# A change to a kernel

A Trainium2 kernel in raw Bass. Each change is traced through the code before it is run; then its result is given, and at the end why.

## The inputs

From the reference program:

~~~python
D_MODEL = 1024
BATCH = 1
SEQ = 512
DEPTH = 2
HEAD_DIM = 64
N_EVEN = (DEPTH + 1) // 2
N_ODD = DEPTH // 2
NORM_EPS = 1e-6
D_FF = ((8 * D_MODEL // 3 + 255) // 256) * 256
POOL_WINDOWS = (2, 4, 8, 16)
POOL_GROUPS = len(POOL_WINDOWS)
POOL_WIDTH = D_MODEL // 4
POOL_GC = POOL_WIDTH // POOL_GROUPS
ATTN_Q_HEADS = (3 * D_MODEL // 4) // HEAD_DIM
ATTN_KV_HEADS = ATTN_Q_HEADS // 3
GQA_GROUP = ATTN_Q_HEADS // ATTN_KV_HEADS
WINDOW = 128
ATTN_BLOCK = 128
ROPE_THETA = 10000.0
EVEN_IN = POOL_WIDTH + (ATTN_Q_HEADS + 2 * ATTN_KV_HEADS) * HEAD_DIM
EVEN_MIX = POOL_WIDTH + ATTN_Q_HEADS * HEAD_DIM
CONV_CH = D_MODEL // 2
CONV_K = 31
SSM_INNER = D_MODEL
SSM_HEAD_DIM = 64
SSM_HEADS = SSM_INNER // SSM_HEAD_DIM
SSM_GROUPS = 4
SSM_STATE = 128
SSM_CONV = 4
SSM_CHUNK = 128
SSM_XBC = SSM_INNER + 2 * SSM_GROUPS * SSM_STATE
ODD_IN = 2 * CONV_CH + SSM_INNER + SSM_XBC + 2 * SSM_HEADS
ODD_MIX = CONV_CH + SSM_INNER
GRID_W = 64
Q_BLOCK = 128
EPS = 1e-6
def setup_inputs(seed=0):
    out = dict(first_inputs(seed))
    for name, value in second_inputs(seed + 1).items():
        if name != "x":
            out[name + "_2"] = value
    return out
def setup_inputs(seed=0):
    import zlib
    import numpy as np
    out = dict(_drawn_inputs(seed))
    spreads = {}
    factors = {'ev_sink': 8.0,
     'cv_ln_b': 4.383,
     'ssm_conv_b': 2.782,
     'q_norm_g_2': 7.412,
     'k_norm_g_2': 7.501,
     'q_a_norm_g_2': 5.779}
    for name, (base, spread) in spreads.items():
        noise = np.random.default_rng([zlib.crc32(name.encode()), seed]).standard_normal(out[name].shape)
        drawn = base * np.exp(spread * noise) if base else spread * noise
        out[name] = jnp.asarray(drawn.astype(out[name].dtype))
    for name, factor in factors.items():
        out[name] = (out[name] * factor).astype(out[name].dtype)
    return out
~~~

## The kernel

This version passes the check below. Parts that the changes do not touch are left out, as marked.

~~~python
from contextlib import ExitStack
import concourse.bass as bass
import numpy as np
from concourse import mybir
P = 128
S = 512
D = 1024
KD = D // P
F = 2816
NF = F // P
EPS = 1e-6
RING = 6
# ... lines 13 to 18 left out
OPEN, WHOLE = 3, 2
FIRST = OPEN + WHOLE
SUM_K, FACTOR_K = 0, 4
DOWN = (8, 8, 6)
ACCS = 5
STAT, SPREAD = 5, 6
# ... lines 25 to 28 left out
HD = 64
NEG = -1e30
POOL_W, Q_HEADS, KV_HEADS = 256, 12, 4
EVEN_PAIRS = [(0, 3), (1, 4), (2, 5), (6, 9), (7, 10), (8, 11)]
# ... lines 33 to 39 stand in the diff
ODD_LINS = 2 * CONV_T + 16 + 1 + 8
LOG_TERMS = 7
QR, KR = 3, 2
RAWS = 5
QK = 96
# ... lines 45 to 50 left out
        self.blocks = 0
        self.tiles = 0
        self.hidden = 0
        self.sums = 0
        self.squares = 0
# ... lines 56 to 62 left out
    def at(self, name):
        return self.marks.get(name, 0)
    def copy(self):
        k = Counts()
        k.blocks, k.tiles, k.hidden, k.sums, k.squares = self.blocks, self.tiles, self.hidden, self.sums, self.squares
# ... lines 68 to 71 left out
    def add(self, name, n):
        self.marks[name] = self.at(name) + n
# ... lines 74 to 80 left out
    def link(self, ins):
        self.eng.wait_ge(self.sem, self.step(ins))
def build(nc, t, stop=99):
    with ExitStack() as ctx:
# ... lines 85 to 88 left out
        def over(under, *tensors):
            with ExitStack() as same:
                return [same.enter_context(nc.sbuf_tensor(name, shape, dt)) for name, shape, dt in tensors]
# ... lines 92 to 94 left out
        xh = sb("xh", [P, KD, S], F32R)
        xl = sb("xl", [P, KD, S], F32R)
        w_raw, = over("w_lo", ("w_raw", [P, RING, 1024], F32))
        w_lo = sb("w_lo", [P, RING, 1024], F32R)
        w_hi = sb("w_hi", [P, RING, 1024], F32R)
        ident = sb("ident", [P, P])
        meancol = sb("meancol", [P, 6])
        gains = sb("gains", [P, 20, KD])
        stat = sb("stat", [P, 2, 48])
# ... lines 104 to 106 left out
        work = sb("work", [P, KD, S])
        sq = work[:, 6:8, :]
        factor = sqsum[:]
# ... lines 110 to 114 left out
        e_tab, e_wg, e_small, e_nsink, e_mask, e_ident, e_pw, e_u, e_a, e_qk, e_v, m_hi, m_lo = over(
# ... lines 116 to 125 left out
        o_tab, o_small, o_a, o_r, o_dt, o_nr, o_mask, identb, o_r3, o_part, o_pick, o_x, o_b, o_c, g_hi, g_lo, o_z, o_g, o_cv = over(
            "hh", *odd_fixed, ("g_hi", [P, CONV_T, S], F32R), ("g_lo", [P, CONV_T, S], F32R),
            ("o_z", [P, KD, S], F32), ("o_g", [P, CONV_T, S], F32), ("o_cv", [P, CONV_T, S], F32))
        o_cb, o_y = over("hh", *[(n + "_", s, d) for n, s, d in odd_fixed], ("o_cb", [P, 2, 4, S], F32),
                         ("o_y", [P, KD, S], F32))[-2:]
# ... lines 131 to 138 stand in the diff
            ("b_turned", [P, 2, S], F32), ("yb_hi", [P, 4, S], F32R), ("yb_lo", [P, 4, S], F32R),
            ("mm_hi", [P, KD, S], F32R), ("mm_lo", [P, KD, S], F32R))[2:]
        c_raw = over("hh", *[(n + "__", s, d) for n, s, d in tab2 + head2 + mid2], ("c_raw", [P, QR + KR, S], F32))[-1]
        hh2, hl2, y_b = over("hh", ("hh2", [P, NH, S], F32R), ("hl2", [P, NH, S], F32R), ("y_b", [P, KD, S], F32))
# ... lines 143 to 146 left out
        bank = [ctx.enter_context(nc.psum_tensor(f"bank{i}", [P, S], F32)) for i in range(8)]
# ... lines 148 to 151 left out
        blocks_done, acc_drained = sem("blocks_done"), sem("acc_drained")
        silu_done, hh_done, hl_done = sem("silu_done"), sem("hh_done"), sem("hl_done")
        y_squared, sum_used = sem("y_squared"), sem("sum_used")
        dve_step = sem("dve_step")
        x_ready, x_squared = sem("x_ready"), sem("x_squared")
        squares_added = sem("squares_added")
        squares_summed, std_ready = sem("squares_summed"), sem("std_ready")
# ... lines 159 to 163 left out
        side_done, raw_copied, rotated = sem("side_done"), sem("raw_copied"), sem("rotated")
        tables_loaded, odd_loaded = sem("tables_loaded"), sem("odd_loaded")
        pooled, pool_rounded, pool_split = sem("pooled"), sem("pool_rounded"), sem("pool_split")
        scores_ready, rowmax_ready, probs_ready = sem("scores_ready"), sem("rowmax_ready"), sem("probs_ready")
# ... lines 168 to 178 left out
        up_done, kr_copied, rstd2_ready, cn_ready = sem("up_done"), sem("kr_copied"), sem("rstd2_ready"), sem("cn_ready")
        gate_ready, merged, merged_rounded, merged_split = (sem(n) for n in ("gate_ready", "merged", "merged_rounded", "merged_split"))
        block = ctx.enter_context(nc.Block())
        def block_done(g):
            return g + 1
        def acc_free(n):
            return n + 1
        def drained(n):
            return ACCS + n + 1
# ... lines 188 to 203 left out
        def rest_block(pool, g):
            slot, width = g % RING, widths[g]
            pool.wait_ge(w_rounded, g + 1)
            for at in range(0, width, PIECE):
                part = slice(at, min(at + PIECE, width))
                ins = pool.tensor_tensor(w_lo[:, slot, part], w_raw[:, slot, part], w_hi[:, slot, part].bitcast(F32), ALU.subtract)
            ins.then_inc(w_rest, 1)
        def three(pe, out, slot, k, hi, lo, first, last):
            wh, wl = w_hi[:, slot, k * P:(k + 1) * P], w_lo[:, slot, k * P:(k + 1) * P]
# ... lines 213 to 215 left out
        def products(pe, out, slot, hi, lo, first, last):
            for k in range(len(hi)):
                mm = three(pe, out, slot, k, hi[k], lo[k], first and k == 0, last and k == len(hi) - 1)
            mm.then_inc(blocks_done, 1)
        def sum_squares(pe, src, first, mean=0, to=STAT):
            for n in range(4):
                mm = pe.matmul(bank[to][:, n:n + 1], src[:, n * P:(n + 1) * P], meancol[:, mean:mean + 1],
                               start=first and n == 0, stop=True, skip_group_check=True)
            mm.then_inc(squares_summed, 1)
# ... lines 225 to 232 stand in the diff
            act.activation(stat[:, 0, 0:4], bank[source][:, 0:4], ACT.Sqrt, bias=EPS).then_inc(std_ready, 1)
        def rstd(dve, c):
            dve.wait_ge(std_ready, c.at("std") + 1)
            dve.reciprocal(stat[:, 1, 0:4], stat[:, 0, 0:4]).then_inc(rstd_ready, 1)
            dve.wait_ge(spread_ready, c.norms + 1)
        def post_sums_pe(pe, e, h):
            pe.wait_ge(sum_used, 2 + e.sums)
            pe.wait_ge(y_squared, e.at("ysq") - 1 + h)
            for n in (2 * h, 2 * h + 1):
                tok = slice(n * P, (n + 1) * P)
                pe.matmul(bank[STAT][:, n:n + 1], sqsum[:, tok], meancol[:, 0:1], start=n == 0, stop=False,
                          skip_group_check=True)
                mm = pe.matmul(bank[STAT][:, n:n + 1], sq[:, 1, tok], meancol[:, 0:1], start=False, stop=True,
                               skip_group_check=True)
            mm.then_inc(squares_summed, 1)
# ... lines 248 to 255 stand in the diff
            act.activation(stat[:, 0, 2 * h:2 * h + 2], bank[STAT][:, 2 * h:2 * h + 2], ACT.Sqrt, bias=EPS)\
               .then_inc(std_ready, 1)
        def post_rstd_dve(dve, e, h):
            dve.wait_ge(std_ready, e.at("std") + 1 + h)
            dve.reciprocal(stat[:, 1, 2 * h:2 * h + 2], stat[:, 0, 2 * h:2 * h + 2]).then_inc(rstd_ready, 1)
# ... lines 261 to 356 left out
        def pre_act(act, e, gain, first, y=None):
# ... lines 358 to 384 left out
        def pre_pe(pe, e, first, late):
            B, T = e.blocks, e.tiles
# ... lines 387 to 509 left out
        def ffn_pe(pe, c, e):
            B, T = c.blocks, c.tiles
# ... lines 512 to 526 left out
        def ffn_act(act, c, e):
            B, T, H = c.blocks, c.tiles, c.hidden
# ... lines 529 to 538 left out
        def ffn_dve(dve, ch, c):
            B, T, H = c.blocks, c.tiles, c.hidden
# ... lines 541 to 562 left out
        def stream_sp(sp, g, arr, n, at=None, then=None):
# ... lines 564 to 570 left out
        def xs_of(hi, lo, n, first=0):
            return [hi[:, first + k, :] for k in range(n)], [lo[:, first + k, :] for k in range(n)]
        def take_block(pe, c):
            g = c.blocks
            pe.wait_ge(w_rest, g + 1)
            c.blocks += 1
            return g % RING
        def project(pe, c, tile, parts):
# ... lines 579 to 598 stand in the diff
            for m in range(first, KD - 1):
# ... lines 600 to 659 left out
        def attend_dve(dve, ch, c, units, turned):
            n = len(units)
            for s in range(n + BEHIND + 3):
                if s < n:
# ... lines 664 to 668 left out
                    ch.link(dve.reduce_max(r[:, 0:2], scores[g % 2][:, :, 0:u["keys"]], mybir.AxisListType.X))
                    if u["nsink"] is not None:
# ... lines 671 to 676 stand in the diff
                    u, g = units[s - 1], c.units + s - 1
                    r = red[:, g % 4, :]
                    dve.wait_ge(probs_ready, g + 1)
                    if u["nsink"] is not None:
                        ch.link(dve.tensor_tensor(r[:, 4:6], r[:, 4:6], r[:, 6:8], ALU.add))
                    dve.reciprocal(r[:, 8:10], r[:, 4:6]).then_inc(sums_inverted, 1)
# ... lines 683 to 687 left out
                    dve.tensor_copy(turned[g % 2][:, 1, 0:u["keys"]], bank[TURNED + 1][:, 0:u["keys"]]).then_inc(copied_b, 1)
# ... lines 689 to 692 left out
                    dve.tensor_tensor(u["lo"], bank[HEADS[hd % 2]][:], u["hi"].bitcast(F32), ALU.subtract)\
                       .then_inc(head_split, 1)
        def attend_act(act, c, units, turned):
            n = len(units)
            for s in range(n + BEHIND + 2):
# ... lines 698 to 704 left out
                if s < n:
                    u, g = units[s], c.units + s
                    r = red[:, g % 4, :]
                    act.wait_ge(rowmax_ready, g + 1)
                    if g >= 4:
                        act.wait_ge(turned_b, g - 3)
# ... lines 711 to 718 stand in the diff
                if 0 <= e < n and e % 4 == 3:
                    u, g, hd = units[e], c.units + e, c.heads + e // 4
                    act.wait_ge(attended, g + 1)
                    act.activation(u["hi"], bank[HEADS[hd % 2]][:], ACT.Copy).then_inc(head_rounded, 1)
# ... lines 723 to 727 left out
                pool.tensor_tensor(p, p, red[:, g % 4, 8:10].unsqueeze(2).broadcast_to([P, 2, u["keys"]]), ALU.mult)\
# ... lines 729 to 732 left out
        NB = S // P
        def even_units():
            units = []
            for j, pair in enumerate(EVEN_PAIRS):
                keys = pair[0] // 3 // 2
                for n in range(NB):
                    lo, hi = max(n - 1, 0), min(n + 1, NB - 1)
                    halves = (slice(0, HD), slice(HD, P))
# ... lines 741 to 752 stand in the diff
                    sp.wait_ge(blocks_done, block_done(c.blocks - 1))
# ... lines 754 to 757 left out
            stream_sp(sp, c.blocks + 12, t["ev_out"], 8)
# ... lines 759 to 765 stand in the diff
            out_end(c)
        def even_pe(pe, c, e):
            k = Counts()
            k.blocks = c.blocks + FIRST
# ... lines 770 to 779 stand in the diff
                    pe.wait_ge(tables_loaded, 48)
                    pe.matmul(out, e_tab[:, 2432:2560], raw[:, i % 4, :], start=True, stop=True).then_inc(side_done, 1)
                else:
                    pe.wait_ge(acc_drained, acc_free(tile))
# ... lines 784 to 789 left out
            B, T = c.blocks + 12, c.tiles + len(EVEN_ORDER)
# ... lines 791 to 825 left out
        def even_dve(dve, ch, c):
# ... lines 827 to 849 left out
            for n, (kind, i) in enumerate(EVEN_ORDER):
# ... lines 851 to 872 left out
                elif kind == "grp":
                    side += 1
                    dve.wait_ge(side_done, side)
                    dve.wait_ge(rotated, sum(k == "rot" for k, _ in EVEN_ORDER[:n]))
                    dve.tensor_scalar(tmp[:, i, :], src, e_small[:, i:i + 1], None, ALU.mult).then_inc(acc_drained, 1)
                    dve.wait_ge(pool_rounded, i + 1)
# ... lines 879 to 887 stand in the diff
            dve.wait_ge(rotated, 8)
            attend_dve(dve, ch, c, even_units(), even_turned)
            k = c.copy()
            k.tiles += len(EVEN_ORDER)
            out_dve(dve, ch, k, 1, c.blocks + 12, y)
        SIGN, BACK, MASK_F, MASK_B = 0, 1, 2, 2 + P
        CW, CB_, LG, LB, SW, SB, DS, NG, DTB, ALOG = 0, 124, 128, 132, 136, 200, 216, 224, 232, 233
        LAST = 2 * CONV_T + 25
# ... lines 896 to 955 left out
        def odd_pe(pe, c, e):
# ... lines 957 to 1030 left out
            B, T = c.blocks + ODD_LINS, T + 9
# ... lines 1032 to 1053 left out
        def odd_act(act, c):
            act.wait_ge(odd_loaded, 32)
            act.activation(o_a[:, 0:1], o_small[0:32, ALOG:ALOG + 1], ACT.Exp).then_inc(a_ready, 1)
            B, T = c.blocks, c.tiles
# ... lines 1058 to 1126 left out
        def odd_dve(dve, ch, c):
            B, T = c.blocks, c.tiles
# ... lines 1129 to 1288 left out
            k.add("std", 1)
            norm_dve(dve, k, o_x, lambda j: o_small[:, NG + j:NG + j + 1])
# ... lines 1291 to 1317 stand in the diff
        mix2_turned = [tmp, b_turned]
        def mix2_sp(sp, c, i):
            def tables():
                sp.wait_ge(blocks_done, block_done(c.blocks - 1))
                sp.dma_start(b_tab[:], t["tab_b"]).then_inc(tables_loaded, 16)
# ... lines 1323 to 1326 left out
            for b, n in enumerate(UP_HEADS):
                w = QR * QK
                load(sp, g + b, t["b_up"][i][:, 3 * b * w:(3 * b + n) * w])
            g += 3
            stream_sp(sp, g, t["b_kv"][i], 2)
            stream_sp(sp, g + 2, t["b_gates"][i], 3 * KD)
# ... lines 1333 to 1346 stand in the diff
            c.tiles += 4 * KD
            c.add("tables", 1)
# ... lines 1349 to 1384 stand in the diff
                        for half in range(many):
                            r = stat[:, 0, col + many * m + half:col + many * m + half + 1].to_broadcast([P, P // many])
                            rows = slice(half * HD, (half + 1) * HD) if many == 2 else slice(0, P)
                            mm = pe.matmul(out[rows, m * P:(m + 1) * P], r, ident[:], start=True, stop=True)
                    mm.then_inc(side_done, 1)
                elif kind == "rotkr":
                    pe.wait_ge(acc_drained, acc_free(tile))
                    pe.wait_ge(raw_copied, c.at("raw") + 1)
                    pe.wait_ge(tables_loaded, 48 + 32 * (c.at("tables") + 1))
                    pe.matmul(out[0:QK, :], b_tab[0:QK, ROT_B:ROT_B + QK], raw[0:QK, 0, :], start=True, stop=True)\
# ... lines 1395 to 1402 stand in the diff
                    pe.wait_ge(raw_copied, c.at("raw") + 1 + i + 1)
                    pe.matmul(out[0:QK, :], b_tab[0:QK, ROT_B:ROT_B + QK], raw[0:QK, (1 + i) % 2, :], start=True, stop=True)\
                      .then_inc(side_done, 1)
                elif kind == "up":
                    pe.wait_ge(acc_drained, acc_free(tile))
# ... lines 1408 to 1411 left out
                    for q in range(QR):
                        at = (i % 3 * QR + q) * QK
                        wh, wl = w_hi[:, up_slot, at:at + QK], w_lo[:, up_slot, at:at + QK]
# ... lines 1415 to 1418 left out
                elif kind == "kn":
# ... lines 1420 to 1422 left out
                    for q in range(KR):
                        at = (i * KR + q) * P
                        wh, wl = w_hi[:, kn_slot, at:at + P], w_lo[:, kn_slot, at:at + P]
                        pe.matmul(out, wh, c_hi[:, QR + q, :], start=q == 0, stop=False)
                        pe.matmul(out, wh, c_lo[:, QR + q, :], start=False, stop=False)
                        mm = pe.matmul(out, wl, c_hi[:, QR + q, :], start=False, stop=q == KR - 1)
                    mm.then_inc(blocks_done if i == 3 else up_done, 1)
                else:
# ... lines 1431 to 1451 stand in the diff
                k.tiles += 1
            attend_pe(pe, k, units, mix2_turned, {len(units) + BEHIND - 1: gate, len(units) + BEHIND: gate})
            for m in range(KD):
# ... lines 1455 to 1459 left out
                slot = take_block(pe, k)
                for q, (hi, lo) in enumerate(((ya_hi, ya_lo), (yb_hi, yb_lo))):
                    pe.wait_ge(acc_drained, acc_free(k.tiles))
                    out = bank[k.tiles % ACCS][:]
                    for j in range(4):
                        at = (4 * q + j) * P
                        wh, wl = w_hi[:, slot, at:at + P], w_lo[:, slot, at:at + P]
# ... lines 1467 to 1469 left out
                    if q:
                        mm.then_inc(blocks_done, 1)
                    k.tiles += 1
            pe.wait_ge(merged_split, KD * (c.at("tables") + 1))
            out_pe(pe, k, e, [xs_of(mm_hi, mm_lo, KD)])
# ... lines 1475 to 1498 stand in the diff
                        if q == (QR if i == RAWS else KR) - 1:
                            act.wait_ge(acc_drained, drained(T + n))
                        else:
                            act.wait_ge(cn_ready, (QR + KR - 2) * c.at("tables") + (q if i == RAWS else QR - 1 + q) + 1)
                        act.activation(c_hi[:, j, :], tmp[:, j % 2, :], ACT.Copy).then_inc(xh_ready, 1)
                elif kind == "up":
                    act.wait_ge(blocks_done if i % 3 == 2 or i == 7 else up_done, block_done(g - 1) if i % 3 == 2 or i == 7
# ... lines 1506 to 1517 stand in the diff
                    round_ahead(act, g)
                    g += 1
                    act.wait_ge(acc_drained, drained(T + 4 * m + q))
                    act.activation(work[:, q, :], work[:, q, :], ACT.Sigmoid,
                                   bias=b_small[:, 8 + KD * q + m:9 + KD * q + m]).then_inc(gate_ready, 1)
# ... lines 1523 to 1530 left out
        def mix2_dve(dve, ch, c):
            T, B, L = c.tiles, c.blocks, c.at("tables")
# ... lines 1533 to 1545 stand in the diff
                    dve.tensor_tensor(c_raw[:, i if kind == "cq" else QR + i, :], src[:], factor, ALU.mult)\
                       .then_inc(acc_drained, 1)
                elif kind == "kr":
# ... lines 1549 to 1561 stand in the diff
                    dve.wait_ge(side_done, side)
                    many = QR if i == RAWS else KR
                    for q in range(many):
                        j = q if i == RAWS else QR + q
# ... lines 1566 to 1574 left out
                elif kind == "rotkr":
                    side, rots = side + 1, rots + 1
                    dve.wait_ge(side_done, side)
                    dve.tensor_tensor(work[0:QK, 0, :], src[0:QK, :], b_tab[0:QK, SIN_B:SIN_B + S], ALU.mult).then_inc(acc_drained, 1)
                    dve.wait_ge(acc_drained, drained(T + n))
                    ch.link(dve.tensor_tensor(krot[0:QK, :], krot[0:QK, :], work[0:QK, 0, :], ALU.add))
                    dve.tensor_tensor(krot[0:QK, :], krot[0:QK, :], factor[0:QK, :], ALU.mult).then_inc(rotated, 1)
                elif kind == "rot":
                    side, rots = side + 1, rots + 1
# ... lines 1584 to 1590 stand in the diff
                    dve.tensor_tensor(b_q[0:QK, i, :], src[0:QK, :], b_tab[0:QK, COS_B:COS_B + S], ALU.mult).then_inc(acc_drained, 1)
                elif kind == "rotup":
                    side, rots = side + 1, rots + 1
                    dve.wait_ge(side_done, side)
                    dve.wait_ge(rotated, rots - 1)
# ... lines 1596 to 1598 left out
                elif kind == "kn":
# ... lines 1600 to 1603 left out
                    ch.link(dve.tensor_copy(b_k[0:HD, 2 * i, :], src[0:HD, :]))
                    dve.tensor_copy(b_k[0:HD, 2 * i + 1, :], src[HD:P, :]).then_inc(acc_drained, 1)
                elif kind == "vb":
                    if i == 3:
# ... lines 1608 to 1617 stand in the diff
                    dve.wait_ge(blocks_done, block_done(g + 3 * m + q))
                    dve.tensor_tensor(work[:, q, :], bank[(T + 4 * m + q) % ACCS][:], factor, ALU.mult).then_inc(acc_drained, 1)
                dve.wait_ge(gate_ready, 2 * (G + m) + 2)
                dve.wait_ge(blocks_done, block_done(g + 3 * m + 2))
# ... lines 1622 to 1659 left out
        def ffn2_act(act, c, e):
            B, T, H = c.blocks, c.tiles, c.hidden
# ... lines 1662 to 1679 left out
        def ffn2_dve(dve, ch, c):
            B, T, H = c.blocks, c.tiles, c.hidden
# ... lines 1682 to 1708 left out
        for kind, _ in PHASES:
# ... lines 1710 to 1846 left out
def tiles_of(w):
    K, N = w.shape
    return np.ascontiguousarray(w.reshape(K // P, P, N // P, P).transpose(2, 1, 0, 3).reshape(N // P, P, K))
# ... lines 1850 to 1869 left out
    row, col = np.repeat(np.arange(S // 64), 64).astype(f), np.tile(np.arange(64), S // 64).astype(f)
# ... lines 1871 to 1882 left out
def lay_out(a):
    r = {}
    r["x"] = np.ascontiguousarray(a["x"][0].T.reshape(KD, P, S).transpose(1, 0, 2))
    gate, up, down = a["ffn_w_gate"], a["ffn_w_up"], a["ffn_w_down"]
# ... lines 1887 to 1924 left out
    r["tab_odd"] = np.concatenate([np.where(back, -1, 1), back, np.where(l >= s, 0, NEG), np.where(l <= s, 0, NEG)],
                                  1).astype(np.float32)
    a_cols = np.concatenate([np.arange(HD) + HD * head for j in range(4) for head in (j, j + 4)])
    ins, ups, kvs, gates, outs, smalls, fup, fdown = ([] for _ in range(8))
    for i in range(2):
# ... lines 1930 to 1940 stand in the diff
        outs.append(tiles_of(a["w_o_2"][i]))
        smalls.append(np.concatenate([np.tile(a["q_norm_g_2"][i], 2)[:, None], np.tile(a["k_norm_g_2"][i], 2)[:, None],
# ... lines 1943 to 1962 left out
~~~

## The check

Each version is built for the chip and then run in the instruction-level simulator with its race detector on. The run must end, and the outputs must be finite and agree with the reference within bounds. A version can fail by a data race, a semaphore race, a deadlock, NaN or inf, wrong values, a read of memory that it has not written, or a refusal by the build. The simulator fills memory that was never written with NaN and refuses most reads of bytes that still belong to an earlier tile.

## Change 1, to the kernel above

~~~diff
--- before.py
+++ after.py
@@ -33,7 +33,7 @@
 EVEN_ORDER = [("lin", 0), ("lin", 1), ("lin", 2), ("lin", 3), ("lin", 4), ("rot", 2), ("rot", 3)]
 for _i in range(5, 10):
     EVEN_ORDER += [("lin", _i)] + ([("grp", (_i - 7) // 2)] if _i in (7, 9) else []) + [("rot", _i - 1)]
-EVEN_ORDER += [("val", 0), ("rot", 9), ("val", 1)]
+EVEN_ORDER += [("val", 0), ("rot", 9), ("val", 1), ("turn", 0), ("turn", 1)]
 CONV_K, CONV_T = 31, 4
 SSM_K = 4
 SH, SG, SN = 16, 4, 128
@@ -131,8 +131,8 @@
         o_sum, o_product = work[:, 4, :], work[:, 4:6, :]
         tab2 = [("b_tab", [P, 4 * S + 2 * P], F32), ("b_small", [P, 24], F32)]
         head2 = [("c_hi", [P, QR + KR, S], F32R), ("c_lo", [P, QR + KR, S], F32R)]
-        mid2 = [("b_qk", [P, RAWS, S], F32), ("b_va", [P, S], F32), ("krot", [P, S], F32), ("gap2", [P, S], F32)]
-        b_tab, b_small, c_hi, c_lo, b_qk, b_va, krot, _, b_q, b_k, b_vb = over(
+        mid2 = [("b_qk", [P, RAWS, S], F32), ("b_va", [P, S], F32), ("krot", [P, S], F32), ("b_rot", [P, P], F32), ("gap2", [P, S - P], F32)]
+        b_tab, b_small, c_hi, c_lo, b_qk, b_va, krot, b_rot, _, b_q, b_k, b_vb = over(
             "hh", *tab2, *head2, *mid2, ("b_q", [P, 8, S], F32), ("b_k", [P, 8, S], F32), ("b_vb", [P, 4, S], F32))
         (ya_hi, ya_lo, b_turned, yb_hi, yb_lo, mm_hi, mm_lo) = over(
             "hh", *[(n + "_", s, d) for n, s, d in tab2], ("ya_hi", [P, 4, S], F32R), ("ya_lo", [P, 4, S], F32R),
@@ -225,8 +225,7 @@
         def spread(pe, c, to=SPREAD):
             pe.wait_ge(rstd_ready, c.norms + 1)
             for n in range(4):
-                mm = pe.matmul(bank[to][:, n * P:(n + 1) * P], stat[:, 1, n:n + 1].to_broadcast([P, P]),
-                               ident[:], start=True, stop=True)
+                mm = pe.transpose(bank[to][:, n * P:(n + 1) * P], stat[:, 1, n:n + 1].to_broadcast([P, P]), ident[:])
             mm.then_inc(spread_ready, 1)
         def std(act, c, n, source=STAT):
             act.wait_ge(squares_summed, c.squares + n)
@@ -248,8 +247,8 @@
         def post_spread_pe(pe, e, h):
             pe.wait_ge(rstd_ready, e.norms + 1 + h)
             for n in (2 * h, 2 * h + 1):
-                mm = pe.matmul(bank[SPREAD + h][:, (n - 2 * h) * P:(n - 2 * h + 1) * P],
-                               stat[:, 1, n:n + 1].to_broadcast([P, P]), ident[:], start=True, stop=True)
+                mm = pe.transpose(bank[SPREAD + h][:, (n - 2 * h) * P:(n - 2 * h + 1) * P],
+                                  stat[:, 1, n:n + 1].to_broadcast([P, P]), ident[:])
             mm.then_inc(spread_ready, 1)
         def post_std_act(act, e, h):
             act.wait_ge(squares_summed, e.squares + 1 + h)
@@ -579,20 +578,6 @@
             pe.wait_ge(acc_drained, acc_free(tile))
             for b, (hi, lo) in enumerate(parts):
                 products(pe, bank[tile % ACCS][:], take_block(pe, c), hi, lo, b == 0, b == len(parts) - 1)
-        def project_values(pe, c, tile):
-            pe.wait_ge(acc_drained, acc_free(tile))
-            slot = take_block(pe, c)
-            for n in range(4):
-                out, tok = bank[tile % ACCS][:, n * P:(n + 1) * P], slice(n * P, (n + 1) * P)
-                for k in range(KD):
-                    wh, wl = w_hi[:, slot, k * P:(k + 1) * P], w_lo[:, slot, k * P:(k + 1) * P]
-                    pe.matmul(out, xh[:, k, tok], wh, start=k == 0, stop=False)
-                    pe.matmul(out, xh[:, k, tok], wl, start=False, stop=False)
-                    mm = pe.matmul(out, xl[:, k, tok], wh, start=False, stop=k == KD - 1)
-            mm.then_inc(blocks_done, 1)
-        def scale_values(dve, out, src):
-            dve.tensor_tensor(out.rearrange("p (n v) -> p n v", v=P), src.rearrange("p (n v) -> p n v", v=P),
-                              stat[:, 1, 0:4].unsqueeze(2).broadcast_to([P, 4, P]), ALU.mult).then_inc(acc_drained, 1)
         def y_begin(dve, ch):
             ch.link(dve.memset(sqsum[:], 0.0))
         def out_pe(pe, c, e, parts, first=0):
@@ -671,6 +656,9 @@
                         ch.link(dve.scalar_tensor_tensor(out=r[:, 2:4], in0=r[:, 0:2], scalar=-u["scale"], in1=u["nsink"],
                                                          op0=ALU.mult, op1=ALU.min))
                         dve.tensor_tensor(r[:, 6:8], r[:, 2:4], u["nsink"], ALU.subtract).then_inc(rowmax_ready, 1)
+                    elif u["col"] is not None:
+                        dve.tensor_tensor(r[:, 2:4], r[:, 0:2], stat[:, 1, 8 + u["col"]:10 + u["col"]], ALU.mult)\
+                           .then_inc(rowmax_ready, 1)
                     else:
                         dve.tensor_scalar(r[:, 2:4], r[:, 0:2], -u["scale"], None, ALU.mult).then_inc(rowmax_ready, 1)
                 if 0 <= s - 1 < n:
@@ -711,8 +699,9 @@
                     if u["nsink"] is not None:
                         act.activation(r[:, 6:8], r[:, 6:8], ACT.Exp)
                     for side in range(2):
+                        scale = u["scale"] if u["col"] is None else stat[:, 0, u["col"] + side:u["col"] + side + 1]
                         ins = act.activation(pbuf[:, g % 4, side, 0:u["keys"]], scores[g % 2][:, side, 0:u["keys"]], ACT.Exp,
-                                             bias=r[:, 2 + side:3 + side], scale=u["scale"],
+                                             bias=r[:, 2 + side:3 + side], scale=scale,
                                              accum_out=r[:, 4 + side:5 + side])
                     ins.then_inc(probs_ready, 1)
                 e = s - BEHIND - 1
@@ -741,12 +730,13 @@
                     units.append(dict(
                         q=[e_qk[half, 2 + j, n * P:(n + 1) * P] for half in halves],
                         k=[e_qk[half, keys, lo * P:(hi + 1) * P] for half in halves],
-                        keys=(hi - lo + 1) * P, scale=HD ** -0.5, n=n, nsink=e_nsink[:, j, :],
+                        keys=(hi - lo + 1) * P, scale=HD ** -0.5, col=None, n=n, nsink=e_nsink[:, j, :],
                         masks=[((m - lo) * P, mask) for m, mask in ((n - 1, 0), (n + 1, 1)) if lo <= m <= hi],
                         v=[[e_v[:, keys, m * P + half.start:m * P + half.stop] for m in range(lo, hi + 1)] for half in halves],
                         hi=m_hi[:, 2 + j, :], lo=m_lo[:, 2 + j, :]))
             return units
         even_turned = [tmp, e_u[:, :, 0:S]]
+        e_vt = work[:, 0:2, :]
         def even_sp(sp, c):
             def tables():
                 if c.blocks:
@@ -759,7 +749,7 @@
         def even_end(c):
             c.blocks += 20
             c.tiles += len(EVEN_ORDER)
-            c.add("side", 10)
+            c.add("side", 12)
             c.add("raw", 8)
             c.add("rotated", 8)
             attend_end(c, even_units())
@@ -770,10 +760,14 @@
             for n, (kind, i) in list(enumerate(EVEN_ORDER))[FIRST:]:
                 tile = c.tiles + n
                 out = bank[tile % ACCS][:]
-                if kind == "lin":
+                if kind in ("lin", "val"):
                     project(pe, k, tile, [xs_of(xh, xl, KD)])
-                elif kind == "val":
-                    project_values(pe, k, tile)
+                elif kind == "turn":
+                    pe.wait_ge(acc_drained, acc_free(tile))
+                    pe.wait_ge(acc_drained, drained(c.tiles + EVEN_ORDER.index(("val", i))))
+                    for m in range(4):
+                        mm = pe.transpose(out[:, m * P:(m + 1) * P], e_vt[:, i, m * P:(m + 1) * P], ident[:])
+                    mm.then_inc(side_done, 1)
                 elif kind == "rot":
                     pe.wait_ge(acc_drained, acc_free(tile))
                     pe.wait_ge(raw_copied, c.at("raw") + i - 2 + 1)
@@ -879,9 +873,13 @@
                     dve.tensor_tensor(m_lo[:, i, :], tmp[:, i, :], m_hi[:, i, :].bitcast(F32), ALU.subtract)\
                        .then_inc(pool_split, 1)
                     dve.wait_ge(pool_split, i + 1)
+                elif kind == "turn":
+                    side += 1
+                    dve.wait_ge(side_done, side)
+                    dve.tensor_copy(e_v[:, i, :], src).then_inc(acc_drained, 1)
                 else:
                     dve.wait_ge(blocks_done, block_done(c.blocks + 10 + i))
-                    scale_values(dve, e_v[:, i, :], src)
+                    dve.tensor_tensor(e_vt[:, i, :], src, factor, ALU.mult).then_inc(acc_drained, 1)
                     if i == 0:
                         constants()
             dve.wait_ge(acc_drained, drained(c.tiles + len(EVEN_ORDER) - 1))
@@ -1291,27 +1289,31 @@
             k.tiles = T2 + 9
             out_dve(dve, ch, k, 2, B + LAST, o_y)
         COS_A, SIN_A, COS_B, SIN_B, ROT_A, ROT_B = 0, S, 2 * S, 3 * S, 4 * S, 4 * S + P
-        NORMS2 = [("qk", i) for i in range(RAWS)] + [("cq", i) for i in range(QR)] + [("kv", i) for i in range(KR)]
+        NORMS2 = [("cq", i) for i in range(QR)] + [("kv", i) for i in range(KR)] + [("qk", i) for i in (4, 0, 1, 2, 3)]
         LINS2 = NORMS2 + [("kr", 0), ("va", 0)]
-        SIDES2 = [("spread", i) for i in (RAWS, RAWS + 1)] + [("spread", i) for i in range(RAWS)] + [("rotkr", 0)]
-        UPS2 = []
-        for _h in range(8):
-            UPS2 += [("up", _h)] + ([("rotup", _h - 1)] if _h else []) + ([("rot", _h)] if _h < RAWS else [])
-        UPS2 += [("kn", 0), ("rotup", 7), ("kn", 1), ("kn", 2), ("kn", 3)] + [("vb", i) for i in range(4)]
-        ORDER2 = LINS2 + SIDES2 + UPS2
+        ORDER2 = NORMS2[:6] + [("sum", i) for i in range(5)]
+        ORDER2 += [("qk", 0), ("spread", RAWS), ("spread", RAWS + 1), ("sum", 5), ("qk", 1), ("spread", 4), ("rot", 0), ("sum", 6)]
+        ORDER2 += [("qk", 2), ("rot", 4), ("rot", 1), ("sum", 7), ("qk", 3), ("rot", 2), ("sum", 8), ("kr", 0), ("rot", 3), ("sum", 9)]
+        ORDER2 += [("va", 0), ("rotkr", 0), ("up", 0), ("turn", 0)]
+        for _h in range(1, 8):
+            ORDER2 += [("up", _h), ("rotup", _h - 1)]
+        ORDER2 += [("kn", 0), ("rotup", 7), ("kn", 1), ("kn", 2), ("kn", 3)] + [("vb", i) for i in range(4)]
+        TILES2 = [item for item in ORDER2 if item[0] != "sum"]
+        ROTS2 = [item for item in ORDER2 if item[0] in ("rot", "rotkr", "rotup")]
+        SIDES2 = 3 + 1
         UP_HEADS = (3, 3, 2)
         def mix2_blocks():
             return [1024] * len(LINS2) + [n * QR * QK for n in UP_HEADS] + [1024, 1024] + [1024] * (3 * KD) + [1024] * KD
         def grouped_units():
             halves = (slice(0, HD), slice(HD, P))
             return [dict(q=[b_qk[half, j, n * P:(n + 1) * P] for half in halves], k=[b_qk[half, 4, :] for half in halves],
-                         keys=S, scale=HD ** -0.5, n=n, nsink=None, masks=[],
+                         keys=S, col=8 * j + 2 * n, n=n, nsink=None, masks=[],
                          v=[[b_va[:, m * P + half.start:m * P + half.stop] for m in range(4)] for half in halves],
                          hi=ya_hi[:, j, :], lo=ya_lo[:, j, :])
                     for j in range(4) for n in range(4)]
         def latent_units():
             return [dict(q=[b_q[0:QK, 2 * j + side, n * P:(n + 1) * P] for side in range(2)],
-                         k=[b_k[0:QK, 2 * j + side, :] for side in range(2)], keys=S, scale=QK ** -0.5, n=n, nsink=None, masks=[],
+                         k=[b_k[0:QK, 2 * j + side, :] for side in range(2)], keys=S, scale=QK ** -0.5, col=None, n=n, nsink=None, masks=[],
                          v=[[b_vb[:, j, m * P + side * HD:m * P + (side + 1) * HD] for m in range(4)] for side in range(2)],
                          hi=yb_hi[:, j, :], lo=yb_lo[:, j, :])
                     for j in range(4) for n in range(4)]
@@ -1333,14 +1335,14 @@
             stream_sp(sp, g + 2 + 3 * KD, t["b_out"][i], KD)
         def mix2_end(c):
             c.blocks += len(mix2_blocks())
-            c.tiles += len(ORDER2)
-            c.add("side", len(SIDES2) + RAWS + 8)
+            c.tiles += len(TILES2)
+            c.add("side", SIDES2 + RAWS + 8 + 1)
             c.add("raw", 1 + 8)
             c.add("rotated", RAWS + 1 + 8)
             c.add("sq", len(NORMS2))
             c.squares += len(NORMS2)
-            c.add("std", 1)
-            c.add("rstd2", 1)
+            c.add("std", 3)
+            c.add("rstd2", 3)
             c.xn += QR + KR
             attend_end(c, grouped_units())
             attend_end(c, latent_units())
@@ -1349,36 +1351,50 @@
             out_end(c)
         def stat_cols(i):
             return slice(8 * i, 8 * i + 8) if i < RAWS else slice(8 * RAWS + 4 * (i - RAWS), 8 * RAWS + 4 * (i - RAWS) + 4)
-        def norm_group(i):
-            return i if i < RAWS else RAWS if i < RAWS + QR else RAWS + 1
+        def norm_group(kind, i):
+            return i if kind == "qk" else RAWS if kind == "cq" else RAWS + 1
+        def b_sq(q):
+            return work[:, 3 + q % 5, :]
+        b_vt = work[:, 1, :]
+        ROOTS2 = {4: slice(8 * RAWS, 48), 5: slice(32, 8 * RAWS), 9: slice(0, 32)}
         def mix2_pe(pe, c, e):
             k = c.copy()
             k.blocks += FIRST
             kn_slot = vb_slot = None
-            def sums(i):
-                pe.wait_ge(x_squared, c.at("sq") + i + 1)
-                col = stat_cols(norm_group(i))
+            def sums(q):
+                kind, i = NORMS2[q]
+                pe.wait_ge(x_squared, c.at("sq") + q + 1)
+                col = stat_cols(norm_group(kind, i))
                 for n in range(4):
-                    src = sq[:, i % 2, n * P:(n + 1) * P]
-                    if i < RAWS:
+                    src = b_sq(q)[:, n * P:(n + 1) * P]
+                    if kind == "qk":
                         mm = pe.matmul(bank[STAT][:, col.start + 2 * n:col.start + 2 * n + 2], src, meancol[:, 4:6],
-                                       start=i == 0 and n == 0, stop=True, skip_group_check=True)
+                                       start=False, stop=True, skip_group_check=True)
                     else:
-                        m = 2 if i < RAWS + QR else 3
+                        m = 2 if kind == "cq" else 3
                         mm = pe.matmul(bank[STAT][:, col.start + n:col.start + n + 1], src, meancol[:, m:m + 1],
-                                       start=False, stop=True, skip_group_check=True)
+                                       start=q == 0 and n == 0, stop=True, skip_group_check=True)
                 mm.then_inc(squares_summed, 1)
-            for n, (kind, i) in enumerate(ORDER2):
+            n = -1
+            for kind, i in ORDER2:
+                if kind == "sum":
+                    sums(i)
+                    continue
+                n += 1
                 tile = c.tiles + n
                 out = bank[tile % ACCS][:]
-                if kind in ("qk", "cq", "kv", "kr"):
+                if kind in ("qk", "cq", "kv", "kr", "va"):
                     if n >= FIRST:
                         project(pe, k, tile, [xs_of(xh, xl, KD)])
-                elif kind == "va":
-                    project_values(pe, k, tile)
+                elif kind == "turn":
+                    pe.wait_ge(acc_drained, acc_free(tile))
+                    pe.wait_ge(acc_drained, drained(c.tiles + TILES2.index(("va", 0))))
+                    for m in range(4):
+                        mm = pe.transpose(out[:, m * P:(m + 1) * P], b_vt[:, m * P:(m + 1) * P], ident[:])
+                    mm.then_inc(side_done, 1)
                 elif kind == "spread":
                     pe.wait_ge(acc_drained, acc_free(tile))
-                    pe.wait_ge(rstd2_ready, c.at("rstd2") + 1)
+                    pe.wait_ge(rstd2_ready, c.at("rstd2") + (2 if i < RAWS else 1))
                     col = stat_cols(i).start
                     for m in range(4):
                         many = 2 if i < RAWS else 1
@@ -1395,8 +1411,8 @@
                       .then_inc(side_done, 1)
                 elif kind == "rot":
                     pe.wait_ge(acc_drained, acc_free(tile))
-                    pe.wait_ge(acc_drained, drained(c.tiles + ORDER2.index(("spread", i))))
-                    pe.matmul(out, b_tab[:, ROT_A:ROT_A + P], b_qk[:, i, :], start=True, stop=True)\
+                    pe.wait_ge(acc_drained, drained(c.tiles + TILES2.index(("qk", i) if i < 4 else ("spread", i))))
+                    pe.matmul(out, b_rot[:] if i < 4 else b_tab[:, ROT_A:ROT_A + P], b_qk[:, i, :], start=True, stop=True)\
                       .then_inc(side_done, 1)
                 elif kind == "rotup":
                     pe.wait_ge(acc_drained, acc_free(tile))
@@ -1431,21 +1447,17 @@
                     pe.wait_ge(acc_drained, acc_free(tile))
                     if i == 0:
                         vb_slot = take_block(pe, k)
-                    for m in range(4):
-                        tok = slice(m * P, (m + 1) * P)
-                        for q in range(KR):
-                            at = (i * KR + q) * P
-                            wh, wl = w_hi[:, vb_slot, at:at + P], w_lo[:, vb_slot, at:at + P]
-                            pe.matmul(out[:, tok], c_hi[:, QR + q, tok], wh, start=q == 0, stop=False)
-                            pe.matmul(out[:, tok], c_hi[:, QR + q, tok], wl, start=False, stop=False)
-                            mm = pe.matmul(out[:, tok], c_lo[:, QR + q, tok], wh, start=False, stop=q == KR - 1)
+                    tok = slice(i * P, (i + 1) * P)
+                    for q in range(KR):
+                        wh, wl = (w[:, vb_slot, q * S:(q + 1) * S] for w in (w_hi, w_lo))
+                        pe.matmul(out, c_hi[:, QR + q, tok], wh, start=q == 0, stop=False)
+                        pe.matmul(out, c_hi[:, QR + q, tok], wl, start=False, stop=False)
+                        mm = pe.matmul(out, c_lo[:, QR + q, tok], wh, start=False, stop=q == KR - 1)
                     mm.then_inc(blocks_done if i == 3 else up_done, 1)
-                if 1 <= n <= len(NORMS2):
-                    sums(n - 1)
-            pe.wait_ge(acc_drained, drained(c.tiles + len(ORDER2) - 1))
+            pe.wait_ge(acc_drained, drained(c.tiles + len(TILES2) - 1))
             pe.wait_ge(rotated, c.at("rotated") + RAWS + 1 + 8)
             pe.wait_ge(kr_copied, c.at("tables") + 1)
-            k.tiles = c.tiles + len(ORDER2)
+            k.tiles = c.tiles + len(TILES2)
             units = grouped_units() + latent_units()
             def gate():
                 project(pe, k, k.tiles, [xs_of(xh, xl, KD)])
@@ -1475,24 +1487,29 @@
         def mix2_act(act, c, layer):
             g = c.blocks
             T = c.tiles
-            for n, (kind, i) in enumerate(ORDER2):
+            n = -1
+            for kind, i in ORDER2:
+                if kind == "sum":
+                    if i in ROOTS2:
+                        act.wait_ge(squares_summed, c.squares + i + 1)
+                        act.activation(stat[:, 0, ROOTS2[i]], bank[STAT][:, ROOTS2[i]], ACT.Sqrt, bias=EPS).then_inc(std_ready, 1)
+                    continue
+                n += 1
                 src = bank[(T + n) % ACCS]
                 if kind in ("qk", "cq", "kv", "kr", "va") or (kind == "up" and i % 3 == 0) or (kind in ("kn", "vb") and i == 0):
-                    if n:
+                    if g >= c.blocks + FIRST:
                         round_ahead(act, g)
                     g += 1
                 if kind in ("qk", "cq", "kv"):
+                    q = NORMS2.index((kind, i))
                     act.wait_ge(acc_drained, drained(T + n))
-                    if n >= 2:
-                        act.wait_ge(squares_summed, c.squares + n - 1)
+                    if q >= 5:
+                        act.wait_ge(squares_summed, c.squares + q - 4)
                     dst = b_qk[:, i, :] if kind == "qk" else c_raw[:, i if kind == "cq" else QR + i, :]
-                    act.activation(sq[:, n % 2, :], dst, ACT.Square).then_inc(x_squared, 1)
+                    act.activation(b_sq(q), dst, ACT.Square).then_inc(x_squared, 1)
                 elif kind == "kr":
                     act.wait_ge(blocks_done, block_done(g - 1))
                     act.activation(raw[0:QK, 0, :], src[0:QK, :], ACT.Copy).then_inc(raw_copied, 1)
-                elif kind == "va":
-                    act.wait_ge(squares_summed, c.squares + len(NORMS2))
-                    act.activation(stat[:, 0, :], bank[STAT][:, 0:48], ACT.Sqrt, bias=EPS).then_inc(std_ready, 1)
                 elif kind == "spread" and i >= RAWS:
                     for q in range(QR if i == RAWS else KR):
                         j = q if i == RAWS else QR + q
@@ -1506,12 +1523,12 @@
                                 else ups(c, i))
                     act.activation(raw[0:QK, (1 + i) % 2, :], src[0:QK, :], ACT.Copy).then_inc(raw_copied, 1)
                 elif kind == "rotkr":
-                    act.wait_ge(rotated, c.at("rotated") + 1)
+                    act.wait_ge(rotated, c.at("rotated") + ROTS2.index(("rotkr", 0)) + 1)
                     act.activation(b_k[HD:QK, :, :], krot[HD:QK, :].unsqueeze(1).broadcast_to([QK - HD, 8, S]), ACT.Copy)\
                        .then_inc(kr_copied, 1)
             k = c.copy()
             attend_act(act, k, grouped_units() + latent_units(), mix2_turned)
-            T += len(ORDER2)
+            T += len(TILES2)
             G = KD * c.at("tables")
             for m in range(KD):
                 for q in range(2):
@@ -1533,13 +1550,24 @@
             side, rots = c.at("side"), c.at("rotated")
             dve.wait_ge(tables_loaded, 48 + 32 * (L + 1))
             xn = c.xn
-            for n, (kind, i) in enumerate(ORDER2):
+            n, lins = -1, 0
+            for kind, i in ORDER2:
+                if kind == "sum":
+                    if i in ROOTS2:
+                        dve.wait_ge(std_ready, c.at("std") + 1 + list(ROOTS2).index(i))
+                        dve.reciprocal(stat[:, 0, ROOTS2[i]], stat[:, 0, ROOTS2[i]]).then_inc(rstd2_ready, 1)
+                    if i == 9:
+                        dve.wait_ge(rstd2_ready, c.at("rstd2") + 3)
+                        ch.link(dve.tensor_scalar(stat[:, 1, 8:40], stat[:, 0, 0:32], -HD ** -0.5, None, ALU.mult))
+                        ch.link(dve.tensor_scalar(stat[:, 0, 0:32], stat[:, 0, 0:32], HD ** -0.5, None, ALU.mult))
+                    continue
+                n += 1
                 src = bank[(T + n) % ACCS]
-                if kind == "va":
-                    dve.wait_ge(std_ready, c.at("std") + 1)
-                    dve.reciprocal(stat[:, 0, :], stat[:, 0, :]).then_inc(rstd2_ready, 1)
-                if n < len(LINS2):
-                    dve.wait_ge(blocks_done, block_done(B + n))
+                if (kind, i) in LINS2:
+                    dve.wait_ge(blocks_done, block_done(B + lins))
+                    lins += 1
+                if (kind, i) == ("qk", 4):
+                    ch.link(dve.tensor_scalar(b_rot[:], b_tab[:, ROT_A:ROT_A + P], b_small[:, 0:1], None, ALU.mult))
                 if kind == "qk":
                     dve.tensor_tensor(b_qk[:, i, :], src[:], factor, ALU.mult).then_inc(acc_drained, 1)
                 elif kind in ("cq", "kv"):
@@ -1549,13 +1577,15 @@
                     dve.wait_ge(raw_copied, c.at("raw") + 1)
                     dve.tensor_tensor(krot[0:QK, :], src[0:QK, :], b_tab[0:QK, COS_B:COS_B + S], ALU.mult).then_inc(acc_drained, 1)
                 elif kind == "va":
-                    scale_values(dve, b_va[:], src[:])
-                    dve.wait_ge(acc_drained, drained(T + n))
+                    dve.tensor_tensor(b_vt, src[:], factor, ALU.mult).then_inc(acc_drained, 1)
+                elif kind == "turn":
+                    side += 1
+                    dve.wait_ge(side_done, side)
+                    dve.tensor_copy(b_va[:], src[:]).then_inc(acc_drained, 1)
                 elif kind == "spread" and i < RAWS:
                     side += 1
                     dve.wait_ge(side_done, side)
-                    gain = b_small[:, 0:1] if i < 4 else b_small[:, 1:2]
-                    dve.scalar_tensor_tensor(out=b_qk[:, i, :], in0=b_qk[:, i, :], scalar=gain, in1=src[:],
+                    dve.scalar_tensor_tensor(out=b_qk[:, i, :], in0=b_qk[:, i, :], scalar=b_small[:, 1:2], in1=src[:],
                                              op0=ALU.mult, op1=ALU.mult).then_inc(acc_drained, 1)
                 elif kind == "spread":
                     side += 1
@@ -1584,7 +1614,11 @@
                     dve.wait_ge(side_done, side)
                     dve.wait_ge(rotated, rots - 1)
                     dve.tensor_tensor(work[:, 0, :], src[:], b_tab[:, SIN_A:SIN_A + S], ALU.mult).then_inc(acc_drained, 1)
-                    ch.link(dve.tensor_tensor(b_qk[:, i, :], b_qk[:, i, :], b_tab[:, COS_A:COS_A + S], ALU.mult))
+                    if i < 4:
+                        ch.link(dve.scalar_tensor_tensor(out=b_qk[:, i, :], in0=b_qk[:, i, :], scalar=b_small[:, 0:1],
+                                                         in1=b_tab[:, COS_A:COS_A + S], op0=ALU.mult, op1=ALU.mult))
+                    else:
+                        ch.link(dve.tensor_tensor(b_qk[:, i, :], b_qk[:, i, :], b_tab[:, COS_A:COS_A + S], ALU.mult))
                     dve.tensor_tensor(b_qk[:, i, :], b_qk[:, i, :], work[:, 0, :], ALU.add).then_inc(rotated, 1)
                 elif kind == "up":
                     dve.wait_ge(raw_copied, c.at("raw") + 1 + i + 1)
@@ -1608,10 +1642,10 @@
                         dve.wait_ge(blocks_done, block_done(B + len(LINS2) + 4))
                     else:
                         dve.wait_ge(up_done, 11 * L + 8 + i + 1)
-                    dve.tensor_copy(b_vb[:, i, :], src[:]).then_inc(acc_drained, 1)
+                    dve.tensor_copy(b_vb[:, :, i * P:(i + 1) * P], src[:].rearrange("p (j v) -> p j v", v=P)).then_inc(acc_drained, 1)
             k = c.copy()
             attend_dve(dve, ch, k, grouped_units() + latent_units(), mix2_turned)
-            T += len(ORDER2)
+            T += len(TILES2)
             G, g = KD * L, B + len(LINS2) + 5
             for m in range(KD):
                 for q in range(2):
@@ -1930,11 +1964,11 @@
         w = a["w_in_2"][i]
         kr = np.zeros((D, P), np.float32)
         kr[:, HD:QK] = w[:, 1408:1440]
-        ins.append(tiles_of(np.concatenate([w[:, a_cols], w[:, 512:640], w[:, 768:1408], kr, w[:, 640:768]], 1)))
+        ins.append(tiles_of(np.concatenate([w[:, 768:1408], w[:, 512:640], w[:, a_cols], kr, w[:, 640:768]], 1)))
         ups.append(a["w_q_up_2"][i].reshape(QR, P, 8, QK).transpose(1, 2, 0, 3).reshape(P, -1))
         kv = a["w_kv_up_2"][i].reshape(KR * P, 8, 2, HD)
-        kvs.append(np.stack([tiles_of(np.ascontiguousarray(kv[:, :, j]).reshape(KR * P, 8 * HD))
-                             .transpose(1, 0, 2).reshape(P, -1) for j in range(2)]))
+        kn, vb = (np.ascontiguousarray(kv[:, :, j]).reshape(KR * P, 8 * HD) for j in range(2))
+        kvs.append(np.stack([tiles_of(kn).transpose(1, 0, 2).reshape(P, -1), vb.reshape(KR, P, 8 * HD).transpose(1, 0, 2).reshape(P, -1)]))
         ga, gb = tiles_of(w[:, 1440:1440 + D]), tiles_of(w[:, 1440 + D:])
         br = np.concatenate([tiles_of(a["w_branch_a_2"][i][a_cols]), tiles_of(a["w_branch_b_2"][i])], 2)
         gates.append(np.stack([ga, gb, br], 1).reshape(3 * KD, P, D))
~~~

### Trace

1. The diff, hunk by hunk.
- `EVEN_ORDER` gains two `turn` tiles. `gap2` is split into `b_rot` and a smaller gap.
- `spread` and `post_spread_pe` become `pe.transpose`.
- `project_values` and `scale_values` go.
- `attend_dve` and `attend_act` take a per-query factor from `stat` through `col`.
- Even phase: `e_vt = work[:, 0:2]`, and side becomes 12.
- mix2: new `ORDER2`, `TILES2`, `ROTS2`, five square slots `work[3:8]`, three roots, and `sum` items on PE, ACT and DVE.
- mix2 ACT: `if n:` becomes `if g >= c.blocks + FIRST:`.
- mix2 DVE: q heads 0..3 skip `spread`, and the gain moves into `b_rot` and the cosine product.
- `vb` is computed per token block. Host layouts for `ins` and `kvs` follow.

2. Transposes. The Trainium skill's TensorE page gives transpose as `in.T @ identity`, the product the removed matmul formed. Input and output are both fp32, [P, P], inside one bank. It clears accumulate bits only in banks where nothing is accumulating. Legal, with the same values.

3. Space. `b_rot` 128 + `gap2` 384 = 512 fp32, equal to the old gap. `b_rot` is written by DVE at `("qk", 4)`. Its first reader is `rot 0` on PE, which waits for drained `qk 0`, a later DVE write. Closed.

4. Even values. `val i` writes `e_vt[:, i]`; PE waits for drained `("val", i)`, transposes four blocks and increments `side_done`; DVE copies to `e_v`. Sides: 8 rot + 2 grp + 2 turn = 12. `e_v[token, m*128+v]` matches the units.

5. Statistic columns. cq uses 40..43, kv 44..47 and qk i uses 8i..8i+7. Only q == 0, n == 0 has `start`. cq adds three tiles and kv two; each qk column is written once onto a clear bit and so overwrites. The values are right.

6. Can ACT read bank STAT while PE writes it? Root 4 reads 40:48; before `sum 5`, PE runs `spread 5`, which waits `rstd2_ready` + 1, after DVE's reciprocal and so after the root. Root 5 reads 32:40; before `sum 6`, PE runs `spread 4`, waiting for + 2. Root 9 follows the last sum. No bank conflict.

7. Counts. `std` and `rstd2` each advance 3, and `list(ROOTS2).index` gives 0, 1, 2. Sides in mix2: 3 spreads + rotkr + 5 rot + 8 rotup + turn = 18 = 4+5+8+1. `ROTS2` is rot 0,4,1,2,3 then rotkr, index 5, so the ACT wait is + 6, correct. Blocks: `LINS2` contains 12 lins, and `lins` follows the host order cq, kv, qk4, qk0..3, kr, va.

8. Square slots. q writes `work[3 + q % 5]`. For q = 5 the wait is `squares_summed >= squares + 1`, so sum 0 has released slot 3; for q = 9 it is + 5, sum 4. Slots 0 and 1 are for rotation and `b_vt`. Neither overlaps the square slots.

9. Attention factor. `col = 8j + 2n`; DVE writes -rstd/8 to `stat[:, 1, 8:40]` and rstd/8 to `stat[:, 0, 0:32]`, linked. ACT reads its pointer after `rowmax_ready`. The scale is positive, so the row maximum stays valid. Rotation commutes with a per-token, per-head factor. Closed.

10. `vb`: slot columns are q*512 + head column, and 2*512 = 1024 fits. Output [token, 512] is stored at `b_vb[:, j, i*P...]`, matching the units.

11. Rounding. `round_ahead` is now skipped for g = B+1..B+4. Its body is left out. If each call rounded exactly one block without a guard, later blocks would lack rounding and PE would hang on `w_rest`; whether it does cannot be settled from the printed lines.

12. In-place rotation of `b_qk`. Before the change, `rot i` came after `spread i`, whose `rstd2_ready` wait followed every square. Now heads 0..3 have no spread. ACT reads `b_qk[:, i]` in `act.activation(b_sq(q), dst, ACT.Square)`, while DVE writes the same bytes at `rot i`. What puts the square first?
- Head 0 (q = 6): `rot 0` follows `spread 4` on PE, which needs root 5. ACT, a strict FIFO, issued the square before that root, and the root's completion increment carries it. Ordered.
- Head 3: DVE at `kr` waits `raw_copied`, which ACT raises after head 3's square. Ordered before `rot 3`.

13. Head 1 (q = 7). The order is `qk 1, spread 4, rot 0, sum 6, qk 2, rot 4, rot 1, sum 7`. PE reaches `rot 1` after `sum 6`, having waited only for `x_squared` + 7, head 0's square. `rot 1` waits `acc_free` and drained `qk 1`, both raised by DVE. Its `side_done` releases DVE, whose other wait, `rotated`, is its own. The square is increment + 8, first awaited by `sum 7`, behind the rotation. `rstd2_ready` + 2 comes from root 5, issued on ACT before this square.

14. Could weights order it? `project(qk 2)` waits `w_rest` for block B+7. Rounding of B+7 would need to come after head 1's square on ACT, that is in the call with g = B+7 itself. The function is named and placed as rounding ahead, so B+7 belongs to an earlier call, before the square. With a lead of one or more blocks no chain exists. The body is left out, so this rests on its name.

15. Head 2 (q = 8) has the same shape: `qk 3, rot 2, sum 8`. PE has waited + 8 from `sum 7`, while head 2's square is + 9. DVE's in-place cosine product can overwrite `b_qk[:, 2]` while ACT is still to read it. ACT carries rounding work in front of these squares, so lateness is possible.

16. Weighing. Arithmetic, layouts, roots and counters hold. The open places are the unordered read and write of `b_qk[:, 1]` and `b_qk[:, 2]`, visible in the printed waits, and the skipped rounding calls, whose effect is hidden. The first needs only that rounding run ahead, so a data race is forecast; a hang comes second.

Verdict before the run: it fails with a data race (chance of passing: 36 in 100).

### Result

The version failed with a data race.

~~~text
RaceCondition: Single-core race (core 0)
WRITE(b_qk) without proper synchronization with prior op READ(b_qk) which is Activation instruction #1182, but this WRITE is only synchronized with Activation instructions through #1180.
Prior Instruction I-25827 : ACT Activation wait:S[squares_summed]>=25 out=[dt.float32@work_set+2560:[[4096, 128], [1, 512]]] in=[dt.float32@b_qk_set+512:[[2560, 128], [1, 512]], 0, 1, 0] func=ActivationFunctionType.Square  update:S[x_squared]++1
Current Instruction I-30709 : DVE TensorScalarPtr out=[dt.float32@b_qk_set+512:[[2560, 128], [1, 512]]] in=[dt.float32@b_qk_set+512:[[2560, 128], [1, 512]], dt.float32@b_small_set:[[24, 128], [1, 1]], dt.float32@b_tab_set:[[2304, 128], [1, 512]]] op0=AluOpType.mult reverse0=False op1=AluOpType.mult reverse1=False apply_transpose=False is_tensor_scalar_addr=False is_scalar_tensor_tensor=True is_tensor_tensor_scan=False negate_second_output=False  update:S[dve_step]++1
~~~

## Trying a fix

Step 13 found it: offset +512 is `b_qk[:, 1]`, Activation #1182 is head 1's square, known to DVE's `rot` product only through #1180. Step 15 gives head 2. DVE itself must wait for that head's `x_squared` count, keeping the new order.

~~~diff
--- before.py
+++ after.py
@@ -1616,4 +1616,5 @@
                     dve.tensor_tensor(work[:, 0, :], src[:], b_tab[:, SIN_A:SIN_A + S], ALU.mult).then_inc(acc_drained, 1)
                     if i < 4:
+                        dve.wait_ge(x_squared, c.at("sq") + NORMS2.index(("qk", i)) + 1)
                         ch.link(dve.scalar_tensor_tensor(out=b_qk[:, i, :], in0=b_qk[:, i, :], scalar=b_small[:, 0:1],
                                                          in1=b_tab[:, COS_A:COS_A + S], op0=ALU.mult, op1=ALU.mult))
~~~

Heads 0 to 3 wait for counts + 7 to + 10, the same counts that PE awaits in `sum 6` to `sum 9`, so each square completes before its overwrite. Head 1's square needs `drained` of `qk 1` and `sum 2`, both earlier, so no cycle appears in the printed lines. Later increments come from ACT in order. A second race in `stat` or `work`, or wrong values hidden so far, is the remaining risk. Chance of passing: 80 in 100.

The patched version passed the check.

The run confirms that the added wait on `x_squared` closes the reported race and that no deadlock or further fault follows in the check; the patched version was not run on a chip. It cures the reported fault for head 1 and closes the same open place for head 2, which step 15 found and no message reported. The wait need not be DVE's own, as the try said: PE could have waited for the same counts before `rot 1` and `rot 2`, since DVE waits for their `side_done`. For heads 0 and 3 the wait repeats an order that step 12 showed. No line of the change is given up, only the chance for DVE's rewrite to overlap the square.

## Why change 1 failed

A wait on a buffer's producer does not cover its readers: the in-place rewrite must be ordered after the read's own increment or a later one from the reader's engine that implies the read is done, directly or through another engine. Before the change each rotation waited for its head's drained `spread`, behind `rstd2_ready` and the root of all ten sums. On a chip a late ACT would square partly rotated data; the Trainium skill's architecture page calls unsynced concurrent access to the same memory a real hazard. Corruption there is possible, not run.

The trace in hindsight. The forecast was right; steps 13 and 15 hold, and step 13 decided the case. Step 14 is false in its block number: in `NORMS2` `("qk", 2)` is item 8, so `project` for it waits for block B+8, while B+7 is head 1's own block, whose `round_ahead` call ACT issues before head 1's square. The call with g = B+8 is the one after that square, so the conclusion for a lead of one or more blocks stands. Step 14 also rested on the left-out body of `round_ahead`; the message confirms that weights gave no such order for head 1. Step 15's pair for head 2 was not reported, but the repair waits there too. Step 11's doubt about skipped rounding calls is settled by the patched version, which keeps `if g >= c.blocks + FIRST:` and does not hang.

To carry over. When a change drops a stage between one engine's read of a buffer and another engine's in-place rewrite of it, look for a chain of waits before the rewrite that starts at that read's own increment, or at a later increment of the reading engine that implies the read is done, as `raw_copied` did for head 3.
